# A change to a kernel

A Trainium2 kernel in Tile. Each change is traced through the code before it is run; then its result is given, and at the end why.

## The inputs

From the reference program:

~~~python
D_MODEL = 2048
BATCH = 1
SEQ = 256
DEPTH = 2
HEAD_DIM = 128
N_GROUPS = 4
HEADS_PER_GROUP = D_MODEL // (N_GROUPS * HEAD_DIM)
GROUP_WIDTH = HEADS_PER_GROUP * HEAD_DIM
DIFF_QK_DIM = HEAD_DIM // 2
Q_BLOCK = 128
MOBA_BLOCK = 256
MOBA_TOPK = 3
MOBA_Q_CHUNK = 32
ROPE_THETA = 10000.0
NORM_EPS = 1e-6
DIFF_SUBLN_EPS = 1e-5
FFN_HIDDEN = -(-8 * D_MODEL // (3 * 256)) * 256
SPLIT_SIZES = (GROUP_WIDTH, GROUP_WIDTH, GROUP_WIDTH, HEADS_PER_GROUP,
               GROUP_WIDTH, GROUP_WIDTH, GROUP_WIDTH,
               GROUP_WIDTH, GROUP_WIDTH, GROUP_WIDTH,
               GROUP_WIDTH, GROUP_WIDTH, GROUP_WIDTH)
IN_COLS = sum(SPLIT_SIZES)
kernel_name = 'hybrid_parallel_heads_fox_moba_diff_stickbreak'
_drawn_inputs = setup_inputs
def setup_inputs(seed: int = 0) -> dict:
    key = jax.random.key(seed)
    ks = jax.random.split(key, 16)
    f32 = jnp.float32
    def nrm(k, shape, scale):
        return jax.random.normal(k, shape, f32) * scale
    return {
        'x': nrm(ks[0], (BATCH, SEQ, D_MODEL), 1.0),
        'w_in': nrm(ks[1], (DEPTH, D_MODEL, IN_COLS), D_MODEL ** -0.5),
        'b_fgate': nrm(ks[2], (DEPTH, HEADS_PER_GROUP), 0.1),
        'w_out': nrm(ks[3], (DEPTH, D_MODEL, D_MODEL), D_MODEL ** -0.5),
        'diff_lq1': nrm(ks[4], (DEPTH, DIFF_QK_DIM), 0.1),
        'diff_lk1': nrm(ks[5], (DEPTH, DIFF_QK_DIM), 0.1),
        'diff_lq2': nrm(ks[6], (DEPTH, DIFF_QK_DIM), 0.1),
        'diff_lk2': nrm(ks[7], (DEPTH, DIFF_QK_DIM), 0.1),
        'diff_subln': 1.0 + nrm(ks[8], (DEPTH, HEAD_DIM), 0.02),
        'attn_norm': 1.0 + nrm(ks[9], (DEPTH, D_MODEL), 0.02),
        'w_gate': nrm(ks[10], (DEPTH, D_MODEL, FFN_HIDDEN), D_MODEL ** -0.5),
        'w_up': nrm(ks[11], (DEPTH, D_MODEL, FFN_HIDDEN), D_MODEL ** -0.5),
        'w_down': nrm(ks[12], (DEPTH, FFN_HIDDEN, D_MODEL), FFN_HIDDEN ** -0.5),
        'ffn_norm': 1.0 + nrm(ks[13], (DEPTH, D_MODEL), 0.02),
        'final_norm': 1.0 + nrm(ks[14], (D_MODEL,), 0.02),
    }
def setup_inputs(seed=0):
    import zlib
    import numpy as np
    out = dict(_drawn_inputs(seed))
    spreads = {}
    factors = {'b_fgate': 4.133, 'diff_subln': 5.739, 'ffn_norm': 3.142, 'final_norm': 2.795}
    for name, (base, spread) in spreads.items():
        noise = np.random.default_rng([zlib.crc32(name.encode()), seed]).standard_normal(out[name].shape)
        drawn = base * np.exp(spread * noise) if base else spread * noise
        out[name] = jnp.asarray(drawn.astype(out[name].dtype))
    for name, factor in factors.items():
        out[name] = (out[name] * factor).astype(out[name].dtype)
    return out
~~~

## The kernel

This version passes the check below.

~~~python
import math
from collections import deque
from contextlib import ExitStack
import numpy as np
import concourse.bass as bass
import concourse.tile as tile
from concourse import mybir
from concourse._compat import with_exitstack
F32 = mybir.dt.float32
F32R = mybir.dt.float32r
BF16 = mybir.dt.bfloat16
AF = mybir.ActivationFunctionType
ALU = mybir.AluOpType
AX = mybir.AxisListType.X
PSUM = bass.MemoryType.PSUM
P = 128
D = 2048
S = 256
DEPTH = 2
WARM = 9
NH = 4
HD = 128
GW = NH * HD
NJ = D // P
FFN = 5632
NF = FFN // P
NFP = NF // 2
EPS = 1e-6
SUB_EPS = 1e-5
NEG = -3.0e38
ORDER = ("diff", "moba", "fox", "sb")
COL0 = {"fox": 0, "moba": 3 * GW + NH, "diff": 6 * GW + NH, "sb": 9 * GW + NH}
FG0 = 3 * GW
HEAD0 = {"fox": 0, "moba": 4, "diff": 8, "sb": 12}
def pair_columns(name, which, hp):
    c0 = COL0[name] + (0 if which == "q" else GW) + hp * 2 * HD
    base = c0 + np.arange(2 * HD).reshape(2, HD)
    if name == "moba":
        h = base.reshape(2, 2, 64)
        return h.transpose(1, 0, 2).reshape(-1)
    if name == "diff":
        h = base.reshape(2, 2, 2, 32)
        return h.transpose(2, 0, 1, 3).reshape(-1)
    return base.reshape(-1)
C_COS = {"moba": 0, "diff": 512}
C_ID = 1024
C_ONE = C_ID + P
C_U = C_ONE + P
C_SL = C_U + P
C_KEEP = C_SL + P
C_TRI = C_KEEP
C_NU = C_TRI + P
C_NONE = C_NU + P
C_MQ = C_NONE + P
C_MK = C_MQ + P
C_ALL = C_MK + P
def constants():
    c = np.zeros((P, C_ALL), np.float32)
    pos = np.arange(S, dtype=np.float32)
    for name, dim in (("moba", HD), ("diff", HD // 2)):
        inv = (1.0 / (np.float32(10000.0) ** (np.arange(0, dim, 2, dtype=np.float32) / np.float32(dim)))).astype(np.float32)
        ang = (pos[:, None] * inv[None, :]).astype(np.float32)
        r = P // (dim // 2)
        c[:, C_COS[name]:C_COS[name] + S] = np.tile(np.cos(ang).T, (r, 1))
        c[:, C_COS[name] + S:C_COS[name] + 2 * S] = np.tile(np.sin(ang).T, (r, 1))
    i = np.arange(P)[:, None]
    j = np.arange(P)[None, :]
    for at, m in ((C_ID, i == j), (C_ONE, i == i + 0 * j), (C_U, i > j), (C_TRI, i <= j), (C_SL, i < j)):
        c[:, at:at + P] = m
    c[:, C_NU:C_NU + P] = -1.0 * (i >= j)
    c[:, C_NONE:C_NONE + P] = -1.0
    c[:, C_MQ:C_MQ + P] = np.where(j > i, NEG, 0.0)
    c[:, C_MK:C_MK + P] = np.where(j <= i, NEG, 0.0)
    return c
V_GA, V_GF, V_WF, V_SUB, V_B, V_LAM = 0, 16, 32, 96, 97, 104
V_LAYER = V_LAM + 4 * 64
V_FIN = DEPTH * V_LAYER
V_ALL = V_FIN + 16
def lay_out(inp):
    x_t = np.ascontiguousarray(inp["x"][0].T.reshape(NJ, P, S).transpose(1, 0, 2))
    vec = np.zeros((P, V_ALL), np.float32)
    blocks = np.empty((sum(n for _, _, n in plan()), P, 1024), np.float32)
    at = 0
    def put(w, rows, cols, wide):
        nonlocal at
        m = w[rows][:, cols] if not isinstance(cols, slice) else w[rows, cols]
        k = 1024 // wide
        nb = m.shape[0] // (k * P)
        blocks[at:at + nb] = m.reshape(nb, k, P, wide).transpose(0, 2, 1, 3).reshape(nb, P, 1024)
        at += nb
    every = slice(None)
    for l in range(DEPTH):
        v = vec[:, l * V_LAYER:(l + 1) * V_LAYER]
        v[:, V_GA:V_GA + 16] = inp["attn_norm"][l].reshape(16, P).T
        v[:, V_GF:V_GF + 16] = inp["ffn_norm"][l].reshape(16, P).T
        v[:, V_WF:V_WF + 64] = inp["w_in"][l][:, FG0:FG0 + NH].reshape(16, P, NH).transpose(1, 0, 2).reshape(P, 64)
        v[:, V_SUB] = inp["diff_subln"][l]
        v[:, V_B:V_B + NH] = inp["b_fgate"][l]
        for n, name in enumerate(("diff_lq1", "diff_lk1", "diff_lq2", "diff_lk2")):
            v[:, V_LAM + 64 * n:V_LAM + 64 * (n + 1)] = inp[name][l]
        for kind, what, nb in plan():
            if what[0] != l:
                continue
            if kind == "pair":
                put(inp["w_in"][l], every, pair_columns(*what[1:]), 256)
            elif kind == "v":
                c0 = COL0[what[1]] + 2 * GW
                put(inp["w_in"][l], every, slice(c0, c0 + GW), 512)
            elif kind == "out":
                order = np.concatenate([HEAD0[g] * P + np.arange(GW) for g in ORDER])
                put(inp["w_out"][l], order, np.arange(what[1] * 256, what[1] * 256 + 256), 256)
            elif kind == "ffn":
                c = slice(what[1] * 256, what[1] * 256 + 256)
                for kb in range(4):
                    rows = slice(kb * 512, kb * 512 + 512)
                    put(inp["w_gate"][l], rows, c, 256)
                    put(inp["w_up"][l], rows, c, 256)
            else:
                put(inp["w_down"][l], every, slice(what[1] * 256, what[1] * 256 + 256), 256)
    vec[:, V_FIN:V_FIN + 16] = inp["final_norm"].reshape(16, P).T
    return {"x_t": x_t, "vec": vec, "w": blocks, "consts": constants()}
def plan():
    out = []
    for l in range(DEPTH):
        for g in ORDER:
            pairs = [("pair", (l, g, which, hp), 4) for which in ("q", "k") for hp in range(2)]
            v = [("v", (l, g), 8)]
            out += v + pairs if g == ORDER[0] else pairs + v
        out += [("out", (l, c), 4) for c in range(8)]
        out += [("ffn", (l, c), 8) for c in range(NFP)]
        out += [("down", (l, c), 11) for c in range(8)]
    return out
@with_exitstack
def trunk(ctx: ExitStack, tc: tile.TileContext, x_t, vec, w, consts, y_t):
    nc = tc.nc
    V, A, G, T = nc.vector, nc.scalar, nc.gpsimd, nc.tensor
    cp = ctx.enter_context(tc.tile_pool(name="cp", bufs=1))
    big = ctx.enter_context(tc.tile_pool(name="big", bufs=1))
    wp = ctx.enter_context(tc.tile_pool(name="wp", bufs=3))
    tp = ctx.enter_context(tc.tile_pool(name="tp", bufs=2))
    ps = ctx.enter_context(tc.tile_pool(name="ps", bufs=4, space=PSUM))
    ctx.enter_context(tc.manual_schedule())
    n_blocks = sum(n for _, _, n in plan())
    raws, halves = {}, {}
    RAW, SPLIT = 4, 3
    def load(b):
        raws[b] = wp.tile([P, 1024], F32, name=f"raw{b}", tag="raw", bufs=RAW)
        nc.sync.dma_start(raws[b], w[b])
    def split_parts(b, parts=1):
        raw = raws.pop(b)
        hi = wp.tile([P, 1024], F32R, name=f"hi{b}", tag="hi", bufs=SPLIT)
        lo = wp.tile([P, 1024], F32R, name=f"lo{b}", tag="lo", bufs=SPLIT)
        n = 1024 // parts
        for i in range(parts):
            c = slice(i * n, i * n + n)
            A.activation(hi[:, c], raw[:, c], AF.Copy)
            V.tensor_tensor(lo[:, c], raw[:, c], hi[:, c].bitcast(F32), op=ALU.subtract)
            yield
        halves[b] = (hi, lo)
    def split(b):
        for _ in split_parts(b):
            pass
    vecs = cp.tile([P, V_ALL], F32, name="vecs")
    x_all = big.tile([P, NJ, S], F32, name="x_all")
    xs = [x_all[:, j] for j in range(NJ)]
    con = cp.tile([P, C_KEEP], F32, name="con")
    con_in = big.tile([P, C_ALL - C_KEEP], F32, name="con_in", tag="t13")
    nc.scalar.dma_start(vecs[:, :V_GF], vec[:, :V_GF])
    beside = {b: [(x_all[:, 2 * b:2 * b + 2], x_t[:, 2 * b:2 * b + 2])] for b in range(1, NJ // 2)}
    for b, (to, of, c0, c1) in enumerate([(con, consts, C_ID, C_KEEP), (con, consts, 512, C_ID), (con, consts, 0, 512),
                                          (vecs, vec, V_GF, V_ALL)]):
        beside[NJ // 2 + b] = [(to[:, c0:c1], of[:, c0:c1])]
    beside[NJ // 2 + 4] = [(con_in, consts[:, C_KEEP:])]
    raws[0] = wp.tile([P, 1024], F32, name="raw0", tag="raw", bufs=RAW)
    for j in range(2):
        nc.sync.dma_start(xs[j], x_t[:, j])
        nc.sync.dma_start(raws[0][:, j * 512:j * 512 + 512], w[0][:, j * 512:j * 512 + 512])
    loaded, done_split = 1, 0
    def run_ahead(b):
        nonlocal loaded, done_split
        while done_split < min(b + SPLIT, n_blocks):
            while loaded < min(done_split + RAW, n_blocks):
                for to, of in beside.get(loaded, ()):
                    nc.sync.dma_start(to, of)
                load(loaded)
                loaded += 1
            if done_split < NJ // 2:
                parts = split_parts(done_split, 1 if done_split else 2)
                for j in range(2 * done_split, 2 * done_split + 2):
                    halves_of_x(j, vcol(0, V_GA + j))
                    next(parts, None)
                for _ in parts:
                    pass
            else:
                split(done_split)
            done_split += 1
    def cst(at, n=P):
        return con[:, at:at + n]
    ident = cst(C_ID)
    id_bf = cp.tile([P, P], BF16, name="id_bf")
    mq_bf = cp.tile([P, P], BF16, name="mq_bf")
    mk_bf = cp.tile([P, P], BF16, name="mk_bf")
    con_r = cp.tile([P, 4, P], F32R, name="con_r")
    tri_r, nu_r, none_r, one_r = (con_r[:, n] for n in range(4))
    def vcol(l, at, n=1):
        return vecs[:, l * V_LAYER + at:l * V_LAYER + at + n]
    evacs, background, spare = deque(), deque(), deque()
    def step(queue):
        if queue:
            try:
                next(queue[0])
            except StopIteration:
                queue.popleft()
                return step(queue)
    def tick():
        step(evacs)
        step(background)
        step(spare)
    def finish(steps):
        while True:
            try:
                next(steps)
            except StopIteration as e:
                return e.value
    def drain(queue):
        while queue:
            step(queue)
    xh = {}
    state = {}
    def new_norm():
        state["acc"] = tp.tile([P, S], F32, name="acc", tag="acc", bufs=1)
    def square_sum(j):
        if j == 0:
            A.activation(state["acc"], xs[0], AF.Square)
        else:
            sq = tp.tile([P, S], F32, name="sq", tag="sq")
            A.activation(sq, xs[j], AF.Square)
            G.tensor_tensor(state["acc"], state["acc"], sq, op=ALU.add)
    def halves_of_x(j, gain, E=V):
        xh[j] = big.tile([P, 2 * S], F32R, name=f"xh{j}", tag=f"xh{j}")
        A.activation(xh[j][:, :S], xs[j], AF.Copy, scale=gain)
        E.scalar_tensor_tensor(xh[j][:, S:], xs[j], gain, xh[j][:, :S].bitcast(F32), op0=ALU.mult, op1=ALU.subtract)
    def inv_sqrt(out, v, n):
        t = tp.tile([P, 2, 8], F32, name="isq", tag="isq")
        A.activation(t[:, 0, :n], v, AF.Ln)
        A.activation(t[:, 0, :n], t[:, 0, :n], AF.Exp, scale=-0.5)
        V.tensor_tensor(t[:, 1, :n], t[:, 0, :n], t[:, 0, :n], op=ALU.mult)
        V.tensor_tensor(t[:, 1, :n], t[:, 1, :n], v, op=ALU.mult)
        V.tensor_scalar(t[:, 1, :n], t[:, 1, :n], -0.5, 1.5, op0=ALU.mult, op1=ALU.add)
        V.tensor_tensor(out, t[:, 0, :n], t[:, 1, :n], op=ALU.mult)
    def diag_product(cols):
        diag = tp.tile([P, 2, P], F32, name="diag", tag="diag", bufs=1)
        for t in range(2):
            V.tensor_scalar(diag[:, t], ident, cols[:, t:t + 1], None, op0=ALU.mult)
        yield
        pbc = ps.tile([P, 512], F32, name="pbc", tag="at")
        for t in range(2):
            T.matmul(pbc[:, t * P:(t + 1) * P], cst(C_ONE), diag[:, t], start=t == 0, stop=t == 1)
        return pbc
    def norm_steps():
        acc = state["acc"]
        yield
        pst = ps.tile([P, 512], F32, name="pss", tag="at")
        for t in range(2):
            T.matmul(pst[:, t:t + 1], acc[:, t * P:(t + 1) * P], cst(C_ONE, 1), start=t == 0, stop=t == 1)
        yield
        v = tp.tile([P, 2], F32, name="v", tag="nv")
        V.tensor_scalar(v, pst[:, :2], 1.0 / D, EPS, op0=ALU.mult, op1=ALU.add)
        rcol = tp.tile([P, 2], F32, name="rcol", tag="rcol")
        inv_sqrt(rcol, v, 2)
        pbc = yield from diag_product(rcol)
        rbc = tp.tile([P, S], F32, name="rbc", tag="rbc", bufs=1)
        A.activation(rbc, pbc[:, :S], AF.Copy)
        state["rcol"], state["rbc"] = rcol, rbc
    def attn_norm_steps(l):
        yield from norm_steps()
        rbc = state["rbc"]
        rope = tp.tile([P, 4, S], F32, name="rope", tag="rope", bufs=1)
        for n in range(4):
            V.tensor_tensor(rope[:, n], con[:, n * S:(n + 1) * S], rbc, op=ALU.mult)
        state["rope"] = {"moba": (rope[:, 0], rope[:, 1]), "diff": (rope[:, 2], rope[:, 3])}
    block = 0
    def pair_product(src):
        nonlocal block
        out = ps.tile([P, 2, S], F32, name="pp", tag="mm")
        for kb in range(4):
            run_ahead(block)
            hi, lo = halves.pop(block)
            for kk in range(4):
                k = kb * 4 + kk
                xk = src[k]
                for c in range(2):
                    at = kk * 256 + c * P
                    T.matmul(out[:, c], hi[:, at:at + P], xk[:, S:], start=k == 0 and c == 0, stop=False)
                    T.matmul(out[:, c], lo[:, at:at + P], xk[:, :S], start=False, stop=False)
                    T.matmul(out[:, c], hi[:, at:at + P], xk[:, :S], start=False, stop=k == NJ - 1 and c == 1)
            block += 1
            tick()
        return out
    def v_product():
        nonlocal block
        outs = [ps.tile([P, GW], F32, name=f"pv{t}", tag="mm") for t in range(2)]
        for kb in range(8):
            run_ahead(block)
            hi, lo = halves.pop(block)
            for kk in range(2):
                k = kb * 2 + kk
                wh, wl = hi[:, kk * GW:(kk + 1) * GW], lo[:, kk * GW:(kk + 1) * GW]
                for t in range(2):
                    xhi, xlo = xh[k][:, t * P:(t + 1) * P], xh[k][:, S + t * P:S + (t + 1) * P]
                    T.matmul(outs[t], xlo, wh, start=k == 0, stop=False)
                    T.matmul(outs[t], xhi, wl, start=False, stop=False)
                    T.matmul(outs[t], xhi, wh, start=False, stop=k == NJ - 1)
            block += 1
            tick()
        return outs
    def product(sources, n_b, tags=("mm",), split_halves=True):
        nonlocal block
        outs = [[ps.tile([P, 2 * S], F32, name=f"po{c}", tag=t) for c in range(2)] for t in tags]
        for kb in range(n_b):
            for n in range(len(tags)):
                run_ahead(block)
                hi, lo = halves.pop(block)
                for kk in range(4):
                    k = kb * 4 + kk
                    xk = sources(k)
                    for c in range(2):
                        at = kk * 256 + c * P
                        end = k == 4 * n_b - 1
                        if split_halves:
                            T.matmul(outs[n][c], hi[:, at:at + P], xk, start=k == 0, stop=False)
                            T.matmul(outs[n][c][:, S:], lo[:, at:at + P], xk[:, :S], start=False, stop=end)
                        else:
                            o = outs[n][c][:, :S]
                            T.matmul(o, hi[:, at:at + P], xk[:, S:], start=k == 0, stop=False)
                            T.matmul(o, lo[:, at:at + P], xk[:, :S], start=False, stop=False)
                            T.matmul(o, hi[:, at:at + P], xk[:, :S], start=False, stop=end)
                block += 1
                tick()
        return outs
    heads = {}
    def tmp(n, shape, name, dtype=F32):
        return big.tile(shape, dtype, name=name, tag=f"t{n}")
    def rope_pair(name, out, hp, pp):
        cos, sin = state["rope"][name]
        mc = tp.tile([P, 2, S], F32, name="mc", tag="mc", bufs=1)
        ms = tp.tile([P, 2, S], F32, name="ms", tag="ms", bufs=1)
        V.tensor_tensor(mc, pp, cos[:, None, :].to_broadcast([P, 2, S]), op=ALU.mult)
        V.tensor_tensor(ms, pp, sin[:, None, :].to_broadcast([P, 2, S]), op=ALU.mult)
        n = 64 if name == "moba" else 32
        yield
        for i in range(P // n):
            if i * n == 64:
                yield
            r = slice(i * n, (i + 1) * n)
            h = 2 * hp + i * n // 64
            to = 0 if name == "moba" else 64 * (i % 2)
            V.tensor_tensor(out[to:to + n, h], mc[r, 0], ms[r, 1], op=ALU.subtract)
            V.tensor_tensor(out[to + n:to + 2 * n, h], mc[r, 1], ms[r, 0], op=ALU.add)
    def plain_pair(out, hp, pp, scale):
        rbc = state["rbc"][:, None, :].to_broadcast([P, 2, S])
        if scale is None:
            V.tensor_tensor(out[:, 2 * hp:2 * hp + 2], pp, rbc, op=ALU.mult)
        else:
            V.scalar_tensor_tensor(out[:, 2 * hp:2 * hp + 2], pp, scale, rbc, op0=ALU.mult, op1=ALU.mult)
        yield
    def softmax_steps(scores, scale, p0, p1, rs, pair_scale=None):
        s0, s1 = scores
        mx = tp.tile([P, 8], F32, name="mx", tag="mx")
        n = 4 // len(s0)
        for i, s in enumerate(s0):
            V.tensor_reduce(mx[:, n * i:n * i + n], s, axis=AX, op=ALU.max, negate=True)
        for i in range(2):
            V.tensor_reduce(mx[:, 4 + 2 * i:6 + 2 * i], s1[i], axis=AX, op=ALU.max, negate=True)
        if scale != 1.0:
            V.tensor_scalar(mx, mx, scale, None, op0=ALU.mult)
        yield
        sums = tp.tile([P, 8], F32, name="sums", tag="sums")
        for u in range(4):
            A.activation(p0[:, u], s0[u // n][:, u % n], AF.Exp, bias=mx[:, u:u + 1], scale=scale, accum_out=sums[:, u:u + 1])
        yield
        for u in range(4):
            A.activation(p1[:, u], s1[u // 2][:, u % 2], AF.Exp, bias=mx[:, 4 + u:5 + u], scale=scale,
                         accum_out=sums[:, 4 + u:5 + u])
        yield
        V.reciprocal(rs, sums)
    def transpose_steps(p0, p1, units, t0, t1):
        a = ps.tile([P, 2, S], F32, name="pta", tag="at")
        b = ps.tile([P, 2, P], F32, name="ptb", tag="at")
        for i, u in enumerate(units):
            T.transpose(a[:, i, :P], p0[:, u], ident)
            T.transpose(a[:, i, P:], p1[:, u, :P], ident)
            T.transpose(b[:, i], p1[:, u, P:], ident)
        yield
        A.activation(t0, a, AF.Copy)
        V.tensor_copy(t1, b)
        yield
    def new_mixed(name, hp):
        i = HEAD0[name] // 2 + hp
        return big.tile([P, 2, 2 * S], F32R, name=f"mix{i}", tag=f"m{i}")
    def mixed_done(name, hp, t):
        for c in range(2):
            heads[HEAD0[name] + 2 * hp + c] = t[:, c]
    def wait_for(ready):
        while "v" not in ready:
            yield
        return ready["v"]
    def pv_steps(name, t0, t1, ready):
        v = yield from wait_for(ready)
        outs = []
        for hp in range(2):
            o = ps.tile([P, 2, S], F32, name="po", tag="at")
            for i in range(2):
                h = 2 * hp + i
                T.matmul(o[:, i], v[:, 0, h * P:(h + 1) * P], t0[:, h], start=i == 0, stop=False)
                T.matmul(o[:, i, P:], v[:, 1, h * P:(h + 1) * P], t1[:, h], start=False, stop=i == 1)
            outs.append(o)
        yield
        for hp, o in enumerate(outs):
            m = new_mixed(name, hp)
            A.activation(m[:, :, :S], o, AF.Copy)
            V.tensor_tensor(m[:, :, S:], o, m[:, :, :S].bitcast(F32), op=ALU.subtract)
            mixed_done(name, hp, m)
        yield
    def gate_steps(l):
        for _ in range(22):
            yield
        acc = big.tile([P, NH, S], F32, name="gacc", tag="m6")
        wf = tp.tile([P, NJ, NH], F32, name="wf", tag="wf", bufs=1)
        V.tensor_tensor(wf, vcol(l, V_WF, 64).rearrange("p (j h) -> p j h", h=NH),
                        vcol(l, V_GA, 16)[:, :, None].to_broadcast([P, NJ, NH]), op=ALU.mult)
        yield
        for j in range(NJ):
            for i in range(2):
                h, g = i, 2 + i
                if j == 0:
                    V.tensor_scalar(acc[:, h], xs[j], wf[:, j, h:h + 1], None, op0=ALU.mult)
                    G.tensor_scalar(acc[:, g], xs[j], wf[:, j, g:g + 1], None, op0=ALU.mult)
                else:
                    V.scalar_tensor_tensor(acc[:, h], xs[j], wf[:, j, h:h + 1], acc[:, h], op0=ALU.mult, op1=ALU.add)
                    t = tp.tile([P, S], F32, name="gt", tag="gt", bufs=1)
                    G.tensor_scalar(t, xs[j], wf[:, j, g:g + 1], None, op0=ALU.mult)
                    G.tensor_tensor(acc[:, g], acc[:, g], t, op=ALU.add)
                yield
        state["gate", l] = acc
    def gate_end_steps(l):
        while ("gate", l) not in state:
            yield
        acc = state["gate", l]
        pf = ps.tile([P, 2, 256], F32, name="pf", tag="at")
        for t in range(2):
            for h in range(NH):
                T.matmul(pf[:, t, h:h + 1], acc[:, h, t * P:(t + 1) * P], cst(C_ONE, 1), start=t == 0 and h == 0,
                         stop=t == 1 and h == NH - 1)
        yield
        f = tp.tile([P, 2, NH], F32, name="f", tag="f", bufs=1)
        e = tp.tile([P, 2, NH], F32, name="e", tag="e", bufs=1)
        for t in range(2):
            V.scalar_tensor_tensor(f[:, t], pf[:, t, :NH], state["rcol"][:, t:t + 1], vcol(l, V_B, NH),
                                   op0=ALU.mult, op1=ALU.add)
        A.activation(e, f, AF.Abs)
        A.activation(e, e, AF.Exp, scale=-1.0)
        A.activation(e, e, AF.Ln, bias=1.0)
        yield
        ls = tp.tile([P, 2, NH], F32, name="ls", tag="ls", bufs=1)
        V.scalar_tensor_tensor(ls, f, 0.0, e, op0=ALU.min, op1=ALU.subtract)
        hi = tp.tile([P, 2, NH], F32R, name="ls_hi", tag="ls_hi", bufs=1)
        V.tensor_copy(hi, ls)
        V.tensor_tensor(ls, ls, hi.bitcast(F32), op=ALU.subtract)
        return hi.bitcast(F32), ls
    def fox_steps(l, q, k, ready):
        ls = yield from gate_end_steps(l)
        p0, p1 = tmp(7, [P, 4, P], "p0"), tmp(6, [P, 4, S], "p1")
        t0, t1 = tmp(10, [P, 4, S], "t0"), tmp(11, [P, 4, P], "t1")
        d0 = tmp(12, [P, 2, NH, P], "d0", F32R)
        d1 = [tmp(t, [P, NH, S], f"d1{t}", F32R) for t in (13, 8)]
        for i in range(2):
            for h in range(NH):
                V.tensor_scalar(d0[:, i, h], cst(C_U), ls[i][:, 0, h:h + 1], None, op0=ALU.mult)
                V.tensor_scalar(d1[i][:, h], cst(C_ONE, S), ls[i][:, 1, h:h + 1], None, op0=ALU.mult)
            yield
        s0 = ps.tile([P, NH, P], F32, name="s0", tag="at")
        for h in range(NH):
            T.matmul(s0[:, h], q[:, h, :P], k[:, h, :P], start=h == 0, stop=False)
        for i in range(2):
            T.matmul(s0, tri_r, d0[:, i], start=False, stop=False)
        for h in range(NH):
            T.matmul(s0[:, h], id_bf, mq_bf, start=False, stop=h == NH - 1)
        yield
        s1 = []
        for n in range(2):
            s = ps.tile([P, 2, S], F32, name=f"s1{n}", tag="at")
            of = slice(2 * n, 2 * n + 2)
            for c in range(2):
                T.matmul(s[:, c], q[:, 2 * n + c, P:], k[:, 2 * n + c], start=c == 0, stop=False)
            for i in range(2):
                T.matmul(s[:, :, :P], one_r, d0[:, i, of], start=False, stop=False)
                T.matmul(s, tri_r, d1[i][:, of], start=False, stop=False)
            for c in range(2):
                T.matmul(s[:, c, P:], id_bf, mq_bf, start=False, stop=c == 1)
            s1.append(s)
            yield
        rs = tp.tile([P, 8], F32, name="rs", tag="rs")
        yield from softmax_steps(([s0], s1), 1.0, p0, p1, rs)
        yield from finish_softmax("fox", p0, p1, rs, t0, t1, ready)
    def finish_softmax(name, p0, p1, rs, t0, t1, ready):
        for u in range(4):
            V.tensor_scalar(p0[:, u], p0[:, u], rs[:, u:u + 1], None, op0=ALU.mult)
            V.tensor_scalar(p1[:, u], p1[:, u], rs[:, 4 + u:5 + u], None, op0=ALU.mult)
        yield
        for hp in range(2):
            yield from transpose_steps(p0, p1, (2 * hp, 2 * hp + 1), t0[:, 2 * hp:2 * hp + 2], t1[:, 2 * hp:2 * hp + 2])
        yield from pv_steps(name, t0, t1, ready)
    def moba_steps(l, q, k, ready):
        p0, p1 = tmp(7, [P, 4, P], "p0"), tmp(6, [P, 4, S], "p1")
        t0, t1 = tmp(10, [P, 4, S], "t0"), tmp(11, [P, 4, P], "t1")
        scores = yield from score_steps([(q[:, h], k[:, h]) for h in range(NH)], 1)
        rs = tp.tile([P, 8], F32, name="rs", tag="rs")
        yield from softmax_steps(scores, HD ** -0.5, p0, p1, rs)
        yield from finish_softmax("moba", p0, p1, rs, t0, t1, ready)
    def score_steps(units, banks):
        n = 4 // banks
        s0, s1 = [], []
        for i in range(banks):
            s = ps.tile([P, n, P], F32, name=f"s0{i}", tag="at")
            for c in range(n):
                qu, ku = units[n * i + c]
                T.matmul(s[:, c], qu[:, :P], ku[:, :P], start=c == 0, stop=False)
            for c in range(n):
                T.matmul(s[:, c], id_bf, mq_bf, start=False, stop=c == n - 1)
            s0.append(s)
        yield
        for i in range(2):
            s = ps.tile([P, 2, S], F32, name=f"s1{i}", tag="at")
            for c in range(2):
                qu, ku = units[2 * i + c]
                T.matmul(s[:, c], qu[:, P:], ku, start=c == 0, stop=False)
            for c in range(2):
                T.matmul(s[:, c, P:], id_bf, mq_bf, start=False, stop=c == 1)
            s1.append(s)
        yield
        return s0, s1
    def diff_steps(l, q, k, ready):
        t0, t1 = tmp(10, [P, 4, S], "t0"), tmp(11, [P, 4, P], "t1")
        nlam = state["nlam", l]
        for hp in range(2):
            p0, p1 = tmp(7 + 2 * hp, [P, 4, P], f"p0{hp}"), tmp(6 + 2 * hp, [P, 4, S], f"p1{hp}")
            units = [(q[s * 64:(s + 1) * 64, h], k[s * 64:(s + 1) * 64, h]) for s in range(2) for h in (2 * hp, 2 * hp + 1)]
            scores = yield from score_steps(units, 2)
            rs = tp.tile([P, 8], F32, name="rs", tag="rs")
            yield from softmax_steps(scores, (HD // 2) ** -0.5, p0, p1, rs)
            second = rs.rearrange("p (t s h) -> p t s h", t=2, s=2)[:, :, 1]
            V.tensor_scalar(second, second, nlam, None, op0=ALU.mult)
            for i in range(2):
                for pt, o in ((p0, 0), (p1, 4)):
                    V.tensor_scalar(pt[:, i], pt[:, i], rs[:, o + i:o + i + 1], None, op0=ALU.mult)
                    V.scalar_tensor_tensor(pt[:, i], pt[:, 2 + i], rs[:, o + 2 + i:o + 3 + i], pt[:, i],
                                           op0=ALU.mult, op1=ALU.add)
            yield
            yield
            yield from transpose_steps(p0, p1, (0, 1), t0[:, 2 * hp:2 * hp + 2], t1[:, 2 * hp:2 * hp + 2])
        v = yield from wait_for(ready)
        os_ = tmp(12, [P, 2, NH, P], "os")
        sq = tmp(13, [P, 2, NH, P], "osq")
        ss = tp.tile([P, 2, NH], F32, name="ss", tag="ss")
        po = []
        for t in range(2):
            o = ps.tile([P, NH, P], F32, name=f"on{t}", tag="at")
            for h in range(NH):
                vh = [v[:, c, h * P:(h + 1) * P] for c in range(2)]
                T.matmul(o[:, h], t0[:, h, t * P:(t + 1) * P], vh[0], start=h == 0, stop=t == 0 and h == NH - 1)
                if t:
                    T.matmul(o[:, h], t1[:, h], vh[1], start=False, stop=h == NH - 1)
            po.append(o)
        yield
        for t in range(2):
            A.activation(sq[:, t], po[t], AF.Square)
            V.tensor_reduce(ss[:, t], sq[:, t], axis=AX, op=ALU.add)
        yield
        V.tensor_scalar(ss, ss, 1.0 / HD, SUB_EPS, op0=ALU.mult, op1=ALU.add)
        ro = tp.tile([P, 2, NH], F32, name="ro", tag="ro")
        inv_sqrt(ro.rearrange("p t h -> p (t h)"), ss.rearrange("p t h -> p (t h)"), 8)
        yield
        for t in range(2):
            V.tensor_tensor(os_[:, t], po[t], ro[:, t, :, None].to_broadcast([P, NH, P]), op=ALU.mult)
        yield
        gs = state["gsub", l]
        for hp in range(2):
            o = ps.tile([P, 2, S], F32, name="ot", tag="at")
            for i in range(2):
                for t in range(2):
                    T.transpose(o[:, i, t * P:(t + 1) * P], os_[:, t, 2 * hp + i], ident)
            m = new_mixed("diff", hp)
            yield
            A.activation(m[:, :, :S], o, AF.Copy, scale=gs)
            V.scalar_tensor_tensor(m[:, :, S:], o, gs, m[:, :, :S].bitcast(F32), op0=ALU.mult, op1=ALU.subtract)
            mixed_done("diff", hp, m)
            yield
    def sb_steps(l, q, k, ready):
        e0, e1 = tmp(6, [P, 4, S], "e0"), tmp(7, [P, 4, P], "e1")
        n0, n1 = tmp(8, [P, 4, S], "n0"), tmp(9, [P, 4, P], "n1")
        t0, t1 = tmp(10, [P, 4, S], "t0"), tmp(11, [P, 4, P], "t1")
        z0 = []
        for i in range(2):
            z = ps.tile([P, 2, S], F32, name=f"z{i}", tag="at")
            for c in range(2):
                h = 2 * i + c
                T.matmul(z[:, c], k[:, h, :P], q[:, h], start=c == 0, stop=c == 1)
            z0.append(z)
        z1 = ps.tile([P, 4, P], F32, name="z1", tag="at")
        for h in range(NH):
            T.matmul(z1[:, h], k[:, h, P:], q[:, h, P:], start=h == 0, stop=h == NH - 1)
        yield
        for i in range(2):
            A.activation(e0[:, 2 * i:2 * i + 2], z0[i], AF.Abs)
        A.activation(e1, z1, AF.Abs)
        yield
        A.activation(e0, e0, AF.Exp, scale=-1.0)
        A.activation(e1, e1, AF.Exp, scale=-1.0)
        A.activation(e0, e0, AF.Ln, bias=1.0)
        A.activation(e1, e1, AF.Ln, bias=1.0)
        yield
        for i in range(2):
            V.scalar_tensor_tensor(n0[:, 2 * i:2 * i + 2], z0[i], 0.0, e0[:, 2 * i:2 * i + 2], op0=ALU.max, op1=ALU.add)
        V.scalar_tensor_tensor(n1, z1, 0.0, e1, op0=ALU.max, op1=ALU.add)
        strict = cst(C_SL)[:, None, :].to_broadcast([P, NH, P])
        V.tensor_tensor(n0[:, :, :P], n0[:, :, :P], strict, op=ALU.mult)
        V.tensor_tensor(n1, n1, strict, op=ALU.mult)
        yield
        h0, h1 = tmp(12, [P, 4, S], "h0", F32R), tmp(13, [P, 4, P], "h1", F32R)
        l0, l1 = tmp(6, [P, 4, S], "l0", F32R), tmp(7, [P, 4, P], "l1", F32R)
        for hi, lo, full in ((h0, l0, n0), (h1, l1, n1)):
            A.activation(hi, full, AF.Copy)
            V.tensor_tensor(lo, full, hi.bitcast(F32), op=ALU.subtract)
        yield
        yield
        for i in range(2):
            of = slice(2 * i, 2 * i + 2)
            for a, b in ((h0, h1), (l0, l1)):
                T.matmul(z0[i], nu_r, a[:, of], start=False, stop=False, skip_group_check=True)
                T.matmul(z0[i][:, :, P:], none_r, b[:, of], start=False, stop=False, skip_group_check=True)
            for c in range(2):
                T.matmul(z0[i][:, c, :P], id_bf, mk_bf, start=False, stop=c == 1, skip_group_check=True)
        for b in (h1, l1):
            T.matmul(z1, nu_r, b, start=False, stop=False, skip_group_check=True)
        for h in range(NH):
            T.matmul(z1[:, h], id_bf, mk_bf, start=False, stop=h == NH - 1, skip_group_check=True)
        yield
        for i in range(2):
            A.activation(t0[:, 2 * i:2 * i + 2], z0[i], AF.Exp)
        A.activation(t1, z1, AF.Exp)
        yield
        yield from pv_steps("sb", t0, t1, ready)
    STEPS = {"fox": fox_steps, "moba": moba_steps, "diff": diff_steps, "sb": sb_steps}
    def setup_steps():
        while loaded < 16:
            yield
        V.tensor_copy(id_bf, ident)
        V.tensor_copy(mq_bf, con_in[:, C_MQ - C_KEEP:C_MQ - C_KEEP + P])
        V.tensor_copy(mk_bf, con_in[:, C_MK - C_KEEP:C_MK - C_KEEP + P])
        A.activation(con_r[:, :3], con_in[:, :3 * P].rearrange("p (n c) -> p n c", n=3), AF.Copy)
        A.activation(one_r, cst(C_ONE), AF.Copy)
        yield
        e = tp.tile([P, DEPTH, 2], F32, name="le", tag="le", bufs=1)
        for l in range(DEPTH):
            lv = vcol(l, V_LAM, 256).rearrange("p (a b d) -> p a b d", a=2, b=2)
            pr = tp.tile([P, 2, 64], F32, name="pr", tag="pr", bufs=1)
            V.tensor_tensor(pr, lv[:, :, 0], lv[:, :, 1], op=ALU.mult)
            V.tensor_reduce(e[:, l], pr, axis=AX, op=ALU.add)
        yield
        A.activation(e, e, AF.Exp)
        yield
        for l in range(DEPTH):
            init = 0.8 - 0.6 * math.exp(-0.3 * l)
            nl = cp.tile([P, 1], F32, name=f"nlam{l}")
            V.tensor_tensor(nl, e[:, l, 1:2], e[:, l, 0:1], op=ALU.subtract)
            V.tensor_scalar(nl, nl, -init, None, op0=ALU.add)
            state["nlam", l] = nl
            gs = cp.tile([P, 1], F32, name=f"gsub{l}")
            V.tensor_scalar(gs, vcol(l, V_SUB), 1.0 - init, None, op0=ALU.mult)
            state["gsub", l] = gs
        yield
    def first_squares():
        for j in range(NJ):
            square_sum(j)
            if j % 2:
                yield
    def attention(l):
        if l == 0:
            evacs.append(first_squares())
        evacs.append(attn_norm_steps(l))
        for n, name in enumerate(ORDER):
            at = 3 * (n % 2)
            qk = {"q": tmp(at, [P, NH, S], "q"), "k": tmp(at + 1, [P, NH, S], "k")}
            vt = tmp(at + 2, [P, 2, GW], "v")
            ready = {}
            def v_part():
                outs = v_product()
                if n:
                    drain(evacs)
                evacs.append(v_steps(vt, outs, ready))
                if n:
                    drain(evacs)
            def pairs():
                for which in ("q", "k"):
                    for hp in range(2):
                        pp = pair_product(xh)
                        if name in ("moba", "diff"):
                            evacs.append(rope_pair(name, qk[which], hp, pp))
                        else:
                            evacs.append(plain_pair(qk[which], hp, pp, HD ** -0.5 if which == "q" else None))
                evacs.append(mark(ready))
            if n == 0:
                if l == 0:
                    background.append(setup_steps())
                spare.append(gate_steps(l))
                v_part()
                pairs()
                background.append(group_steps(l, name, qk, ready))
            else:
                pairs()
                background.append(group_steps(l, name, qk, ready))
                v_part()
    def v_steps(vt, outs, ready):
        for t in range(2):
            A.activation(vt[:, t], outs[t], AF.Copy, scale=state["rcol"][:, t:t + 1])
        ready["v"] = vt
        yield
    def mark(ready):
        ready["qk"] = True
        yield
    def group_steps(l, name, qk, ready):
        while "qk" not in ready:
            yield
        yield from STEPS[name](l, qk["q"], qk["k"], ready)
    def add_to_x(j, po, gain):
        t = tp.tile([P, S], F32, name="xt", tag="g")
        V.tensor_tensor(t, xs[j], po[:, S:], op=ALU.add)
        V.tensor_tensor(xs[j], t, po[:, :S], op=ALU.add)
        if gain is not None:
            halves_of_x(j, gain)
        square_sum(j)
        if gain is None:
            A.activation(xs[j], xs[j], AF.Copy, scale=vecs[:, V_FIN + j:V_FIN + j + 1])
        yield
    def out_projection(l):
        order = [HEAD0[g] + h for g in ORDER for h in range(NH)]
        new_norm()
        def source(k):
            if order[k] not in heads:
                drain(background)
            return heads[order[k]]
        for c in range(8):
            [po] = product(source, 4)
            for i in range(2):
                j = 2 * c + i
                evacs.append(add_to_x(j, po[i], vcol(l, V_GF + j)))
        heads.clear()
    def ffn(l):
        act = {}
        def act_steps(c, gates, ups):
            rbc = state["rbc"]
            a = big.tile([P, 2, 2 * S], F32R, name=f"act{c}", tag=f"m{c}" if c < 8 else f"t{c - 8}")
            for i in range(2):
                g = tp.tile([P, S], F32, name="g", tag="g")
                u = tp.tile([P, S], F32, name="u", tag="u")
                for src, dst in ((gates[i], g), (ups[i], u)):
                    A.activation(dst, src[:, S:], AF.Copy)
                    V.tensor_tensor(dst, src[:, :S], dst, op=ALU.add)
                    V.tensor_tensor(dst, dst, rbc, op=ALU.mult)
                yield
                A.activation(g, g, AF.Silu)
                V.tensor_tensor(u, u, g, op=ALU.mult)
                A.activation(a[:, i, :S], u, AF.Copy)
                V.tensor_tensor(a[:, i, S:], u, a[:, i, :S].bitcast(F32), op=ALU.subtract)
                act[2 * c + i] = a[:, i]
                yield
        def source(k):
            if k not in act:
                drain(evacs)
            return act[k]
        evacs.append(norm_steps())
        for c in range(NFP):
            gates, ups = product(lambda k: xh[k], 4, ("mm", "at"))
            evacs.append(act_steps(c, gates, ups))
        new_norm()
        last = l + 1 == DEPTH
        for c in range(7 if last else 8):
            if last and c == 6:
                A.activation(tp.tile([P, 1], F32, name="pre", tag="pre", bufs=1), cst(C_ONE, 1), AF.Sqrt)
            [po] = product(source, 11)
            for i in range(2):
                j = 2 * c + i
                evacs.append(add_to_x(j, po[i], None if last else vcol(l + 1, V_GA + j)))
        if last:
            final_norm(product(source, 11, split_halves=False)[0])
    def final_norm(po):
        drain(evacs)
        sums = ps.tile([P, 2], F32, name="sums_ps", tag="at")
        def add(sq, first, last):
            for t in range(2):
                T.matmul(sums[:, t:t + 1], sq[:, t * P:(t + 1) * P], cst(C_ONE, 1), start=first and t == 0,
                         stop=last and t == 1)
        add(state["acc"], True, False)
        for i in range(2):
            j = NJ - 2 + i
            V.tensor_tensor(xs[j], xs[j], po[i][:, :S], op=ALU.add)
            sq = tp.tile([P, S], F32, name="sq", tag="sq")
            A.activation(sq, xs[j], AF.Square)
            add(sq, False, i == 1)
        v = tp.tile([P, 2], F32, name="v", tag="nv")
        V.tensor_scalar(v, sums, 1.0 / D, EPS, op0=ALU.mult, op1=ALU.add)
        r = tp.tile([P, 2, 2], F32, name="rf", tag="rf", bufs=1)
        A.activation(r[:, 0], v, AF.Sqrt)
        for j in range(NJ - 2, NJ):
            A.activation(xs[j], xs[j], AF.Copy, scale=vecs[:, V_FIN + j:V_FIN + j + 1])
        V.reciprocal(r[:, 0], r[:, 0])
        V.tensor_tensor(r[:, 1], r[:, 0], r[:, 0], op=ALU.mult)
        V.scalar_tensor_tensor(r[:, 1], r[:, 1], -0.5, v, op0=ALU.mult, op1=ALU.mult)
        V.scalar_tensor_tensor(r[:, 0], r[:, 1], 1.5, r[:, 0], op0=ALU.add, op1=ALU.mult)
        pbc = finish(diag_product(r[:, 0]))
        rbc = tp.tile([P, S], F32, name="rbc", tag="rbc", bufs=1)
        A.activation(rbc, pbc[:, :S], AF.Copy)
        at = 0
        for n in (1, 1, 2, 2, 2, 2, 1, 1):
            for j in range(at, at + n):
                V.tensor_tensor(xs[j], xs[j], pbc[:, :S], op=ALU.mult)
            nc.sync.dma_start(y_t[:, at:at + n], x_all[:, at:at + n])
            at += n
        for j in range(at, NJ, 2):
            for i in range(2):
                G.tensor_tensor(xs[j + i], xs[j + i], rbc, op=ALU.mult)
            nc.scalar.dma_start(y_t[:, j:j + 2], x_all[:, j:j + 2])
    zero = tp.tile([P, 2 * S], BF16, name="zero", tag="g")
    pre = tp.tile([P, 1], F32, name="pre", tag="pre", bufs=1)
    G.memset(pre, 0.0)
    A.activation(pre, pre, AF.Copy)
    V.memset(zero, 0.0)
    pz = ps.tile([P, 2 * S], F32, name="pz", tag="at")
    for n in range(WARM):
        T.matmul(pz, zero[:, :P], zero, start=n == 0, stop=n == WARM - 1)
    new_norm()
    for l in range(DEPTH):
        attention(l)
        out_projection(l)
        ffn(l)
def kernel(**inputs):
    import concourse.bacc as bacc
    from concourse.bass_utils import run_bass_kernel_spmd
    nc = bacc.Bacc("TRN2", target_bir_lowering=False, num_devices=1)
    arrays = lay_out({k: np.asarray(v) for k, v in inputs.items()})
    args = [nc.dram_tensor(n, a.shape, F32, kind="ExternalInput").ap() for n, a in arrays.items()]
    y = nc.dram_tensor("y_t", (P, NJ, S), F32, kind="ExternalOutput").ap()
    with tile.TileContext(nc) as tc:
        trunk(tc, *args, y)
    r = run_bass_kernel_spmd(nc, [arrays], core_ids=[0])
    got = r.results[0]["y_t"]
    return np.ascontiguousarray(got.transpose(1, 0, 2).reshape(D, S).T)[None]
~~~

## The check

Each version is built for the chip and then run in the instruction-level simulator with its race detector on. The run must end, and the outputs must be finite and agree with the reference within bounds. A version can fail by a data race, a semaphore race, a deadlock, NaN or inf, wrong values, a read of memory that it has not written, or a refusal by the build. The simulator fills memory that was never written with NaN and refuses most reads of bytes that still belong to an earlier tile. Tile gives a tile its slot at its first write; tiles of one tag take their slots in the order in which the code first writes them, while other ready work may be reordered; a deadlock over slots is found when the kernel is built. The race detector takes semaphore waits and drains, with what follows from them, as order. Queue order serves between TensorE's matmuls and transposes, except in the row-tile case below; on another engine it does not order a compute instruction's write after an earlier compute instruction's read, whatever the distance. It also counts as data races, when nothing orders them, two engines on one PSUM bank and 32-partition quadrant, reads included; two matmuls from different row tiles of one tiling mode into one bank and quadrant; and two Pool instructions in which different Q7 cores both read or both write the same 16 partitions, the cores being counted from each operand's start partition. A wait on an engine's compute instruction covers its earlier compute instructions. Most reads of SBUF or PSUM bytes last written under another tensor's name are refused, padding included.

## Change 1, to the kernel above

~~~diff
--- before.py
+++ after.py
@@ -108,7 +108,7 @@
                 put(inp["w_in"][l], every, slice(c0, c0 + GW), 512)
             elif kind == "out":
                 order = np.concatenate([HEAD0[g] * P + np.arange(GW) for g in ORDER])
-                put(inp["w_out"][l], order, np.arange(what[1] * 256, what[1] * 256 + 256), 256)
+                put(inp["w_out"][l], order[what[2] * 512:what[2] * 512 + 512], np.arange(what[1] * 256, what[1] * 256 + 256), 256)
             elif kind == "ffn":
                 c = slice(what[1] * 256, what[1] * 256 + 256)
                 for kb in range(4):
@@ -119,6 +119,8 @@
                 put(inp["w_down"][l], every, slice(what[1] * 256, what[1] * 256 + 256), 256)
     vec[:, V_FIN:V_FIN + 16] = inp["final_norm"].reshape(16, P).T
     return {"x_t": x_t, "vec": vec, "w": blocks, "consts": constants()}
+OUT_ORDER = [(c, kb) for c in range(2) for kb in range(3)] + [(0, 3), (1, 3)]
+OUT_ORDER += [(c, kb) for c in range(2, 8) for kb in range(4)]
 def plan():
     out = []
     for l in range(DEPTH):
@@ -126,7 +128,7 @@
             pairs = [("pair", (l, g, which, hp), 4) for which in ("q", "k") for hp in range(2)]
             v = [("v", (l, g), 8)]
             out += v + pairs if g == ORDER[0] else pairs + v
-        out += [("out", (l, c), 4) for c in range(8)]
+        out += [("out", (l, c, kb), 1) for c, kb in OUT_ORDER]
         out += [("ffn", (l, c), 8) for c in range(NFP)]
         out += [("down", (l, c), 11) for c in range(8)]
     return out
@@ -314,29 +316,30 @@
             block += 1
             tick()
         return outs
-    def product(sources, n_b, tags=("mm",), split_halves=True):
+    def product(sources, n_b, tags=("mm",), order=None, split_halves=True):
         nonlocal block
-        outs = [[ps.tile([P, 2 * S], F32, name=f"po{c}", tag=t) for c in range(2)] for t in tags]
-        for kb in range(n_b):
-            for n in range(len(tags)):
-                run_ahead(block)
-                hi, lo = halves.pop(block)
-                for kk in range(4):
-                    k = kb * 4 + kk
-                    xk = sources(k)
-                    for c in range(2):
-                        at = kk * 256 + c * P
-                        end = k == 4 * n_b - 1
-                        if split_halves:
-                            T.matmul(outs[n][c], hi[:, at:at + P], xk, start=k == 0, stop=False)
-                            T.matmul(outs[n][c][:, S:], lo[:, at:at + P], xk[:, :S], start=False, stop=end)
-                        else:
-                            o = outs[n][c][:, :S]
-                            T.matmul(o, hi[:, at:at + P], xk[:, S:], start=k == 0, stop=False)
-                            T.matmul(o, lo[:, at:at + P], xk[:, :S], start=False, stop=False)
-                            T.matmul(o, hi[:, at:at + P], xk[:, :S], start=False, stop=end)
-                block += 1
-                tick()
+        outs = [None] * len(tags)
+        for n, kb in order or [(n, kb) for kb in range(n_b) for n in range(len(tags))]:
+            if kb == 0:
+                outs[n] = [ps.tile([P, 2 * S], F32, name=f"po{c}", tag=tags[n]) for c in range(2)]
+            run_ahead(block)
+            hi, lo = halves.pop(block)
+            for kk in range(4):
+                k = kb * 4 + kk
+                xk = sources(k)
+                for c in range(2):
+                    at = kk * 256 + c * P
+                    end = k == 4 * n_b - 1
+                    if split_halves:
+                        T.matmul(outs[n][c], hi[:, at:at + P], xk, start=k == 0, stop=False)
+                        T.matmul(outs[n][c][:, S:], lo[:, at:at + P], xk[:, :S], start=False, stop=end)
+                    else:
+                        o = outs[n][c][:, :S]
+                        T.matmul(o, hi[:, at:at + P], xk[:, S:], start=k == 0, stop=False)
+                        T.matmul(o, lo[:, at:at + P], xk[:, :S], start=False, stop=False)
+                        T.matmul(o, hi[:, at:at + P], xk[:, :S], start=False, stop=end)
+            block += 1
+            tick()
         return outs
     heads = {}
     def tmp(n, shape, name, dtype=F32):
@@ -617,6 +620,7 @@
         yield
         A.activation(e0, e0, AF.Exp, scale=-1.0)
         A.activation(e1, e1, AF.Exp, scale=-1.0)
+        yield
         A.activation(e0, e0, AF.Ln, bias=1.0)
         A.activation(e1, e1, AF.Ln, bias=1.0)
         yield
@@ -750,11 +754,13 @@
             if order[k] not in heads:
                 drain(background)
             return heads[order[k]]
-        for c in range(8):
-            [po] = product(source, 4)
-            for i in range(2):
-                j = 2 * c + i
-                evacs.append(add_to_x(j, po[i], vcol(l, V_GF + j)))
+        c = 0
+        while c < 8:
+            n = 1 if c else 2
+            pos = product(source, 4, ("mm",) * n, OUT_ORDER[:8] if n == 2 else None)
+            for j in range(2 * c, 2 * (c + n)):
+                evacs.append(add_to_x(j, pos[j // 2 - c][j % 2], vcol(l, V_GF + j)))
+            c += n
         heads.clear()
     def ffn(l):
         act = {}
~~~

### Trace

1. Hunks in order.
 - `put` for `"out"`: takes 512 rows of `order`, chosen by `what[2]`, instead of all 2048.
 - `OUT_ORDER`: new list of (c, kb).
 - `plan`: 32 one-block `"out"` entries replace 8 four-block ones.
 - `product`: new parameter `order`; output tiles are made when `kb == 0` is met; the loop body is otherwise the old one. It touches PSUM tags "mm" and "at", and `hi`/`lo` slots.
 - `sb_steps`: one more `yield` between Exp and Ln on `e0`, `e1`.
 - `out_projection`: columns 0 and 1 go through one `product` call with tags ("mm","mm"); the four `add_to_x` are queued after it; columns 2..7 go singly.

2. Host layout. `m` is 512 x 256, `k = 1024 // 256 = 4`, `nb = 512 // 512 = 1`, which equals the 1 in the plan entry. The length of `OUT_ORDER` is 6 + 2 + 24 = 32, as many blocks as 8 x 4. Its first eight entries are (0,0),(0,1),(0,2),(1,0),(1,1),(1,2),(0,3),(1,3). `out_projection` passes exactly `OUT_ORDER[:8]`, then kb 0..3 for each later c. Stream and consumer agree, and `n_blocks` is unchanged.

3. Callers of `product`. `product(source, 11, split_halves=False)` uses a keyword, so the new positional parameter does not catch it. The ffn call `(…, 4, ("mm", "at"))` gets `order=None` and yields (0,0),(1,0),(0,1),…, the former order. Its tiles are first written in nearly the same sequence, two per tag. Nothing is lost here.

4. Is the accumulation of two interleaved column pairs sound? Each `po` is [128, 512] fp32 = 2 KiB, one bank. Four tiles fill the four "mm" banks. The `start` at k == 0 clears only its own bank, as the Trainium skill's PSUM page states. Column 0's chain pauses after kb = 2 and resumes at (0,3) with `start=False`; column 1's matmuls are in other banks. The sums are right.

5. Are the four "mm" banks available for the joint call? The previous users are the q/k pair products and the two `pv` tiles of group sb. For n = 3, `v_part` calls `drain(evacs)` before and after appending `v_steps`, so all readers of the earlier "mm" tiles are written before `out_projection` starts. The joint call gets its four banks.

6. Heads. At (0,3), `source(12)` finds sb's head missing and runs `drain(background)`, which emits the remaining attention steps. Those use "at" banks and the `t*`/`m*` tags, not "mm". The extra `yield` in `sb_steps` only spreads emission: the Ln still follows the Exp on the same tiles in code, and the dependency on `e0` is tracked. Heads of fox, if late, are brought out by the same drain.

7. What is in `evacs` at the end of the joint call? It was empty at its start, and nothing was appended during its eight ticks. Then four `add_to_x` generators for j = 0..3 are appended, none stepped. At this point all four "mm" banks hold `po` tiles whose only readers, `xs[j] + po[:, S:]` and `t + po[:, :S]`, have not been written.

8. Next call, c = 2, first block number b. `run_ahead(b)` splits up to b+2; `hi`/`lo` have three slots, and b+2 takes the slots of b-1, whose matmuls belong to the joint call. That proceeds. Then the matmul for k = 0, c = 0 first-writes a new "mm" tile. All four slots are taken, so it must wait for the release of column 0's first tile, that is for `add_to_x(0)`. The next output half, k = 0, c = 1, first-writes a second new tile and needs column 0's second tile released, that is `add_to_x(1)`.

9. Where are those readers written? `tick()` comes after the block's matmuls and does `step(evacs)` once. One `next` on `add_to_x` runs its whole body to its single `yield`; the following step meets StopIteration, pops, and runs the next generator. So `add_to_x(0)` is written after block b's matmuls, and `add_to_x(1)` after block b+1's.

10. Does a reader on another engine, written later, still get through? For j = 0 it can: VectorE has only splits up to b+2 before it, and its input is complete. For j = 1 the code in between is `run_ahead(b+1)`, which emits the split of b+3: `A.activation(hi…)` and `V.tensor_tensor(lo…)`. Those tiles reuse the slots of `hi(b)`, `lo(b)`, since b+1 and b+2 hold the other two. The slots are freed only when all of block b's matmuls have run.

11. The chain, then: block b's matmuls at k = 0, c = 1 wait for `add_to_x(1)` on VectorE; `add_to_x(1)` stands behind the `lo(b+3)` subtraction in VectorE's queue, which the Trainium skill's PSUM page calls strict FIFO; that subtraction waits for block b's matmuls. This is a cycle over the "mm" and `hi`/`lo` slots.

12. Was this avoided before? Formerly column 0's two `add_to_x` were written in the first two of column 1's four ticks, while column 1 used the other two banks. Column 2 then found its pair of banks already with written readers. The joint call removes that spare pair.

13. Could reordering break the cycle? `add_to_x(1)` is ready data-wise and could be hoisted above the split of b+3. The kernel enters `tc.manual_schedule()`, whose body is not printed; its name and the hand-placed ticks and drains point to instructions kept in written order. If the schedule is kept, the cycle holds on every run, in layer 0 already.

14. Other places. The remaining columns 3..7 would repeat the former two-bank rhythm. No new operand is illegal, and SBUF space is unchanged. No read of unwritten data shows: `xh[j]` and `acc` have the same writers.

15. Weighing: layout, accumulation and the added yield hold. The certain fault in written order is the slot cycle at out-projection column 2 of layer 0, which the build should report as a deadlock. The remaining doubt is whether the scheduler may hoist the readers.

Verdict before the run: it deadlocks (chance of passing: 10 in 100).

### Result

The version deadlocked.

~~~text
DeadlockException: Deadlock detected!
Tile po1_3667 (needed by I-3676, InstMatmult from kernel.py::334) is waiting for a slot of tag 'mm' of pool 'ps' (bufs=4); all of that tag's slots are held by po0_3548, po0_3666, po1_3450, po1_3549.
Tile raw111_3728 (needed by I-3729, InstDMACopy from kernel.py::150) is waiting for a slot of tag 'raw' of pool 'wp' (bufs=4); all of that tag's slots are held by raw107_3622, raw108_3644, raw109_3668, raw110_3697.
Tile hi107_3699 (needed by I-3701, InstActivation from kernel.py::158) is waiting for a slot of tag 'hi' of pool 'wp' (bufs=3); all of that tag's slots are held by hi104_3624, hi105_3646, hi106_3670.
If the tiles on a line above must be live at the same time, raise bufs= for their tag or give some of them another tag.
  line 860, in kernel: with tile.TileContext(nc) as tc:
~~~

## Trying a fix

Step 11 found this cycle: po1_3667 is column 2's second half and waits for po1_3450, column 0's; po0_3548 and po1_3549 are column 1's. Likewise hi107 waits for hi104, column 2's first block. Column 0's readers must be written before block 104.

~~~diff
--- before.py
+++ after.py
@@ -761,4 +761,6 @@
             for j in range(2 * c, 2 * (c + n)):
                 evacs.append(add_to_x(j, pos[j // 2 - c][j % 2], vcol(l, V_GF + j)))
+            if n == 2:
+                drain(evacs)
             c += n
         heads.clear()
~~~

All four `add_to_x` bodies now stand before the split for block 106 and column 2's matmuls. They need only matmuls already written, so the "mm" banks free. Columns 3 to 7 keep the two-bank rhythm. `xh0` to `xh3` were last read by attention, and `xt` and `sq` have in-order readers. No tile or byte is added. The remaining risk is a fault in the interleaved columns or the extra `yield` that the build's stop hid. Chance of passing: 92 in 100.

The patched version passed the check.

The run confirms the cure, though not on a chip. The drain gives up the spread of four `add_to_x` over ticks; `add_to_x(2)` and `add_to_x(3)` could come later. The interleaving stays. "Column 0's readers must be written before block 104" is too strict: stepping `evacs` until `add_to_x(1)` is written, after block 104's matmuls and before the split of block 107, also breaks this cycle. The extra `yield` was not tested alone.

## Why change 1 failed

The rule, from the message and the code: a slot is freed only after its readers, so, where each queue keeps the written order, none of these may stand behind work in its own queue that waits for the slot's next user. Before the change, one column's two `add_to_x` were written in the next column's ticks, while that column's tiles took the other two `mm` banks.

On a chip. The build stops while the instructions are being ordered, so no program exists and nothing reaches a chip.

The trace in hindsight. The build's message bears out the verdict before the run. Steps 8 to 11 decided it.

Step 6 is false at "finds sb's head missing and runs `drain(background)`": `mark` runs at the second tick of sb's `v_product`, fox's 17 steps being over by then, which leaves 7 + 6 = 13 background steps before (0,3). `sb_steps` has nine yields with the new one, and `mixed_done` comes for both head pairs in the 11th step. The heads are there; the fault is unaffected.

Step 13 rested on the unprinted body of `manual_schedule()`; the result settles that the reader was not hoisted over the split. The patched version does not lean on such a hoist, since its drain writes the readers ahead of both.

To carry over. When a change makes one call hold every slot of a tag, find where each tile's last reader is written, and check that it comes before any work in its own queue, such as a split, that waits for the instructions which take over that tile's slot.
